# A change to a kernel

A Trainium2 kernel in Tile for eight cores. Each change is traced through the code before it is run; then its result is given, and at the end why.

## The inputs

From the reference program:

~~~python
D_MODEL = 1024
BATCH = 1
SEQ = 1024
DEPTH = 1
CHUNK = 64
EPS = 1e-6
D_FF = 2816
S5_WIDTH = D_MODEL
S5_GROUP = 16
S5_GROUPS = S5_WIDTH // S5_GROUP
S5_STATE = 64
D_INNER = 2 * D_MODEL
SSD_HEADDIM = 64
SSD_HEADS = D_INNER // SSD_HEADDIM
SSD_GROUPS = 8
SSD_HPG = SSD_HEADS // SSD_GROUPS
SSD_STATE = 128
CONV_K = 4
CONV_DIM = D_INNER + 2 * SSD_GROUPS * SSD_STATE
N_BRANCH = 2
IN_SPLITS = (S5_WIDTH, D_INNER, CONV_DIM, SSD_HEADS, N_BRANCH * D_MODEL)
D_IN = S5_WIDTH + D_INNER + CONV_DIM + SSD_HEADS + N_BRANCH * D_MODEL
kernel_name = "hybrid_s5_ssd_gated_macaron"
~~~

The reference program's inputs, by name, type and shape, before any split over the cores:

~~~text
x: bfloat16 [1, 1024, 1024]
ffn1_norm: bfloat16 [1, 1024]
ffn1_w_gate: bfloat16 [1, 1024, 2816]
ffn1_w_up: bfloat16 [1, 1024, 2816]
ffn1_w_down: bfloat16 [1, 2816, 1024]
mix_norm: bfloat16 [1, 1024]
w_in: bfloat16 [1, 1024, 9248]
conv_w: bfloat16 [1, 4, 4096]
conv_b: bfloat16 [1, 4096]
s5_A_re: bfloat16 [1, 64, 64]
s5_A_im: bfloat16 [1, 64, 64]
s5_log_dt: bfloat16 [1, 64]
s5_B_re: bfloat16 [1, 64, 64, 16]
s5_B_im: bfloat16 [1, 64, 64, 16]
s5_C_re: bfloat16 [1, 64, 16, 64]
s5_C_im: bfloat16 [1, 64, 16, 64]
s5_D: bfloat16 [1, 1024]
s5_w_glu: bfloat16 [1, 1024, 1024]
s5_b_glu: bfloat16 [1, 1024]
ssd_A_log: bfloat16 [1, 32]
ssd_dt_bias: bfloat16 [1, 32]
ssd_D: bfloat16 [1, 32]
ssd_norm: bfloat16 [1, 2048]
w_proj_s5: bfloat16 [1, 1024, 1024]
w_proj_ssd: bfloat16 [1, 2048, 1024]
b_gate: bfloat16 [1, 2048]
w_out: bfloat16 [1, 1024, 1024]
ffn2_norm: bfloat16 [1, 1024]
ffn2_w_gate: bfloat16 [1, 1024, 2816]
ffn2_w_up: bfloat16 [1, 1024, 2816]
ffn2_w_down: bfloat16 [1, 2816, 1024]
final_norm: bfloat16 [1024]
~~~

## The kernel

This version passes the check below. Parts that the changes do not touch are left out, as marked.

~~~python
import ml_dtypes
import numpy as np
import concourse.tile as tile
import concourse.bass as bass
from concourse import mybir
BF = mybir.dt.bfloat16
F32 = mybir.dt.float32
ACT = mybir.ActivationFunctionType
ALU = mybir.AluOpType
ALL = [list(range(8))]
W8 = ("core_a", "core_b", "hbm")
D = 1024
FF = 2816
EPS = 1e-6
MAGIC = 12582912.0
TWO_PI = 6.283185
def input_shard_spec():
    return {
        "ffn1_w_gate": (None, None, W8),
        "ffn1_w_up": (None, None, W8),
        "s5_A_re": (None, W8, None),
        "s5_A_im": (None, W8, None),
        "s5_log_dt": (None, W8),
        "s5_B_re": (None, W8, None, None),
        "s5_B_im": (None, W8, None, None),
        "s5_C_re": (None, W8, None, None),
        "s5_C_im": (None, W8, None, None),
        "s5_D": (None, W8),
        "ssd_D": (None, W8),
    }
def _consts():
    k = np.arange(128)
    ident = np.eye(128)
    tri = (k[:, None] <= k[None, :]).astype(np.float32)
    upper = (k[:, None] > k[None, :]).astype(np.float32)
    packed = np.concatenate([ident, tri, upper], axis=1).astype(ml_dtypes.bfloat16)
    kvec = np.repeat(np.arange(9)[None], 128, 0)
    cvec = np.repeat(np.arange(128)[None], 128, 0)
    g2 = np.stack([(k // 64 == 0), (k // 64 == 1)], 1)
    par = np.stack([((k // 16) % 2 == 0), ((k // 16) % 2 == 1)], 1)
    packf = np.concatenate([kvec, cvec, g2, par, tri], axis=1).astype(np.float32)
    return packed, packf
def kernel(tc: tile.TileContext, ins: dict, outs: list) -> None:
    nc = tc.nc
    pid = nc.partition_id()
# ... lines 46 to 48 left out
    win = ins["w_in"]
# ... lines 50 to 56 left out
    with sb_cm as sb, wp_cm as wp, wk_cm as wk, pa_cm as pa, pb_cm as pb, pt_cm as pt:
        def psA(name="psA", dtype=F32, n=512):
            return pa.tile([128, n], dtype, name=name, tag="A")
        def psS(name="psS", dtype=F32, n=512):
            return pa.tile([128, n], dtype, name=name, tag="S")
        def psT(name="psT", dtype=BF, n=1024):
            return pt.tile([128, n], dtype, name=name, tag="T")
        def psB(name="psB", n=512):
            return pb.tile([128, n], F32, name=name, tag="B")
        ea = ea_cm.__enter__()
        cb = sb.tile([128, 384], BF, name="cb")
        nc.scalar.dma_start(out=cb[:], in_=cb_d[:, :])
        n1rows = ea.tile([8, 128], BF, name="n1rows")
        nc.scalar.dma_start(out=n1rows[:], in_=ins["ffn1_norm"][0, :].rearrange("(k p) -> k p", p=128))
        def wraw(name):
            return wp.tile([128, 4096], BF, name=name, tag="w")
        junk = sb.tile([1, 1], F32, name="junk", bufs=1)
        hold = [None]
        def hold_loads(cc):
            with tc.issue_after(cc.last_trigger.ins):
                hold[0] = nc.gpsimd.memset(junk[:], 0.0).ins
        def held(dma):
            if hold[0] is not None:
                tc.add_manual_dep(dma.ins, hold[0].name, mybir.DependencyInfo(mybir.DependencyClass.Sync, mybir.DependencyReason.DATA), reason="loads behind the exchange")
        xa = []
        for b in range(8):
            if b % 4 == 0:
                xt4 = wraw("xa")
            xa.append(xt4[:, 1024 * (b % 4):1024 * (b % 4) + 1024])
            nc.sync.dma_start(out=xa[b], in_=ins["x"][0, 128 * b:128 * b + 128, :])
            if b == 1:
                G1 = wraw("G1")[:, 0:2816].rearrange("p (k c) -> p k c", k=8)
                nc.sync.dma_start(out=G1, in_=ins["ffn1_w_gate"][0].rearrange("(k p) c -> p k c", p=128))
            if b == 3:
                U1 = wraw("U1")[:, 0:2816].rearrange("p (k c) -> p k c", k=8)
                nc.sync.dma_start(out=U1, in_=ins["ffn1_w_up"][0].rearrange("(k p) c -> p k c", p=128))
        raw = ea.tile([128, 3, 4], BF, name="raw")
# ... lines 94 to 99 left out
        braw = ea.tile([128, 2, 4, 16], BF, name="braw")
        nc.sync.dma_start(out=braw[:, 0], in_=ins["s5_B_re"][0].rearrange("(q g) n m -> (g n) q m", g=2))
        nc.sync.dma_start(out=braw[:, 1], in_=ins["s5_B_im"][0].rearrange("(q g) n m -> (g n) q m", g=2))
        craw = ea.tile([128, 2, 64], BF, name="craw")
        nc.sync.dma_start(out=craw[:, 0], in_=ins["s5_C_re"][0].rearrange("g m n -> (g m) n"))
        nc.sync.dma_start(out=craw[:, 1], in_=ins["s5_C_im"][0].rearrange("g m n -> (g m) n"))
        cf = sb.tile([128, cf_np.shape[1]], F32, name="cf")
        nc.sync.dma_start(out=cf[:], in_=cf_d[:, :])
        kvec, cvec, g2m, parm, trif = cf[:, 0:9], cf[:, 9:137], cf[:, 137:139], cf[:, 139:141], cf[:, 141:269]
        ident, tri, upper = cb[:, 0:128], cb[:, 128:256], cb[:, 256:384]
        wdt = sb.tile([128, 8, 32], BF, name="wdt")
        nc.sync.dma_start(out=wdt[:], in_=win[0, :, 7168:7200].rearrange("(k p) c -> p k c", p=128))
        dtb = sb.tile([1, 32], BF, name="dtb")
        nc.sync.dma_start(out=dtb[:], in_=ins["ssd_dt_bias"][:, :])
        alog = sb.tile([128, 32], BF, name="alog")
        nc.sync.dma_start(out=alog[:], in_=ins["ssd_A_log"][0, :].partition_broadcast(128))
        dh = sb.tile([128, 4], BF, name="dh")
        nc.sync.dma_start(out=dh[:], in_=ins["ssd_D"][0, :].partition_broadcast(128))
        n1c = sb.tile([128, 8], F32, name="n1c")
# ... lines 119 to 121 left out
        v, g_ = nc.vector, nc.gpsimd
        mhalf = sb.tile([128, 1], F32, name="mhalf")
        nc.vector.memset(mhalf[:], -0.5)
        ones_f = sb.tile([128, 128], F32, name="ones_f")
        nc.vector.memset(ones_f[:], 1.0)
        ones_row = sb.tile([1, 128], BF, name="ones_row")
        nc.vector.memset(ones_row[:], 1.0)
        def rms_scale(src, n, name, sq):
            ss = sb.tile([128, 1], F32, name=name + "_ss")
            nc.scalar.activation(sq, src, ACT.Square, accum_out=ss[:])
            ms = sb.tile([128, 1], F32, name=name + "_ms")
            nc.vector.tensor_scalar(ms[:], ss[:], 1.0 / n, EPS, ALU.mult, ALU.add)
            r = sb.tile([128, 1], F32, name=name + "_r")
            nc.gpsimd.tensor_tensor(r[:], ms[:], mhalf[:], ALU.pow)
            return r
# ... lines 137 to 151 left out
        def norm_T(src, xb16, scale, name):
            jk = wk.tile([128, 512], BF, name=name + "_jk", tag="h", bufs=1)
            ss = sb.tile([128, 2], F32, name=name + "_ss")
            for h in range(2):
                hs = slice(512 * h, 512 * h + 512)
                nc.scalar.activation(jk[:], src[:, hs], ACT.Square, scale=D ** -0.5, accum_out=ss[:, h:h + 1])
            ms = sb.tile([128, 1], F32, name=name + "_ms")
            nc.vector.tensor_scalar(ms[:], ss[:, 0:1], ss[:, 1:2], EPS, ALU.add, ALU.add)
            r = sb.tile([128, 1], F32, name=name + "_r")
            nc.gpsimd.tensor_tensor(r[:], ms[:], mhalf[:], ALU.pow)
            dg = sb.tile([128, 128], BF, name=name + "_dg")
            nc.vector.tensor_scalar(dg[:], ident, r[:], None, ALU.mult)
            hT = sb.tile([128, 8, 128], BF, name=name + "_hT")
            ps = [psA(name + "_p"), psS(name + "_p")]
            for b in range(2):
                for k in range(4):
                    self_last[0] = nc.tensor.matmul(ps[b][:, 128 * k:128 * k + 128], xb16[:, 512 * b + 128 * k:512 * b + 128 * k + 128], dg[:], start=True, stop=True)
                view = ps[b][:].rearrange("p (k t) -> p k t", t=128)
                if b == 0:
                    nc.vector.tensor_tensor(hT[:, 0:4, :], view, scale[:, 0:4].unsqueeze(2).to_broadcast([128, 4, 128]), ALU.mult)
                else:
                    for k in range(4):
                        nc.scalar.activation(hT[:, 4 + k, :], view[:, k, :], ACT.Copy, scale=scale[:, 4 + k:5 + k])
            return hT
        def wtile(src, name):
            t = wp.tile([128, 4096], BF, name=name, tag="w")
            k, c = src.shape[1], src.shape[2]
            v = t[:, 0:k * c].rearrange("p (k c) -> p k c", k=k)
            held(nc.sync.dma_start(out=v, in_=src))
            return v
        def wcols(w2d, lo, n, name):
            return wtile(w2d[:, lo:lo + n].rearrange("(k p) c -> p k c", p=128), name)
        def wrows(w2d, lo, n, name):
            return wtile(w2d[lo:lo + n, :].rearrange("(k p) c -> p k c", p=128), name)
        def ffn(hT, pre, xres, xout):
            wg, wu, wd = ins[pre + "_w_gate"][0], ins[pre + "_w_up"][0], ins[pre + "_w_down"][0]
            acc = [psB(pre + "_acc") for h in range(2)]
            lo = 0
            while lo < FF:
                n = min(512, FF - lo)
                nf = n // 128
                G = wcols(wg, lo, n, pre + "_G")
                U = wcols(wu, lo, n, pre + "_U")
                Dn = wrows(wd, lo, n, pre + "_D")
                pg, pu = psA("pg"), psS("pu")
                for w, p in ((G, pg), (U, pu)):
                    for f in range(nf):
                        for k in range(8):
                            nc.tensor.matmul(p[:, f * 128:(f + 1) * 128], w[:, k, f * 128:(f + 1) * 128], hT[:, k, :], start=k == 0, stop=k == 7)
                sg = wk.tile([128, 512], BF, name="sg", tag="sg")
                nc.scalar.activation(sg[:, 0:n], pg[:, 0:n], ACT.Silu)
                a = wk.tile([128, 512], BF, name="a", tag="a", bufs=2)
                nc.vector.tensor_tensor(a[:, 0:n], pu[:, 0:n], sg[:, 0:n], ALU.mult)
                for f, h in ([(f, h) for f in range(nf) for h in range(2)] if lo + n < FF else [(f, h) for h in range(2) for f in range(nf)]):
                        nc.tensor.matmul(acc[h][:], a[:, f * 128:(f + 1) * 128], Dn[:, f, h * 512:(h + 1) * 512],
                                         start=(lo == 0 and f == 0), stop=(lo + n == FF and f == nf - 1))
                lo += n
            for h in range(2):
                hs = slice(512 * h, 512 * h + 512)
                nc.vector.scalar_tensor_tensor(xout[:, hs], acc[h][:], 0.5, xres[:, hs], ALU.mult, ALU.add)
        h1 = ea.tile([128, 8, 8, 128], BF, name="h1")
        ss1 = ea.tile([128, 8], F32, name="ss1")
        r1 = ea.tile([128, 8], F32, name="r1")
        for b in range(8):
            bs = slice(b, b + 1)
            xn = ea.tile([128, D], BF, name="xn", bufs=2)
            if b == 0:
                v.scalar_tensor_tensor(xn[:], xa[b], 1.0, xa[b], ALU.mult, ALU.mult, accum_out=ss1[:, bs])
            else:
                nc.scalar.activation(xn[:], xa[b], ACT.Square, accum_out=ss1[:, bs])
            nc.vector.tensor_scalar(ss1[:, bs], ss1[:, bs], 1.0 / D, EPS, ALU.mult, ALU.add)
            nc.gpsimd.tensor_tensor(r1[:, bs], ss1[:, bs], mhalf[:], ALU.pow)
            nc.vector.tensor_scalar(xn[:], xa[b], r1[:, bs], None, ALU.mult)
            p = psT("pxn")
            for k in range(8):
                nc.tensor.transpose(p[:, k * 128:(k + 1) * 128], xn[:, k * 128:(k + 1) * 128], ident)
            pvw = p[:].rearrange("p (k t) -> p k t", t=128)
            lastv = nc.vector.tensor_tensor(h1[:, 0:5, b, :], pvw[:, 0:5, :], n1c[:, 0:5].unsqueeze(2).to_broadcast([128, 5, 128]), ALU.mult)
            for k in range(5, 8):
                lasta = nc.scalar.activation(h1[:, k, b, :], pvw[:, k, :], ACT.Copy, scale=n1c[:, k:k + 1])
        with tc.issue_after(lastv.ins), tc.issue_after(lasta.ins):
            cdup = ea.tile([128, 2, 2, 64], BF, name="cdup")
# ... lines 234 to 236 left out
            cl = ea.tile([128, 2, 128], F32, name="cl")
# ... lines 238 to 242 left out
        xb = ea.tile([128, D], BF, name="xb")
        wd1 = ins["ffn1_w_down"][0].rearrange("(r q) c -> q r c", q=352)
        wdt_ = []
        wz = []
        def down_tile(i):
            j, rr = divmod(i, 2)
            m = 128 if j < 2 else 96
            dv = wraw("wd1")[:].rearrange("p (k c) -> p k c", k=4)
            held(nc.sync.dma_start(out=dv[0:m], in_=wd1[128 * j:128 * j + m, 4 * rr:4 * rr + 4, :]))
            wdt_.append(dv)
        def down_loads(j):
            if j == 0:
                down_tile(4)
                down_tile(5)
                held(nc.sync.dma_start(out=xb[:], in_=ins["x"][0, bass.ds(pid * 128, 128), :]))
            elif j == 1:
                for c in range(2):
                    wz.append(wcols(win[0], 1024 + 512 * c, 512, "wz"))
            else:
                for c in range(2, 4):
                    wz.append(wcols(win[0], 1024 + 512 * c, 512, "wz"))
        for i in range(4):
            down_tile(i)
        rows = ea.tile([128, 128], BF, name="rows")
# ... lines 267 to 281 left out
        for j in range(3):
            m = 128 if j < 2 else 96
            act = ea.tile([128, 8, 128], BF, name="act", bufs=2)
            nt = 2 if j == 0 else 4
            for s in range(0, 8, nt):
                n = nt * 128
                pg, pu = psA("pg"), psS("pu")
                for w, p in ((G1, pg), (U1, pu)):
                    for k in range(8):
                        nc.tensor.matmul(p[0:m, 0:n], w[:, k, 128 * j:128 * j + m], h1[:, k, s:s + nt, :].rearrange("p b t -> p (b t)"), start=k == 0, stop=k == 7)
                sg = wk.tile([128, 512], BF, name="sg", tag="sg")
                nc.scalar.activation(sg[0:m, 0:n], pg[0:m, 0:n], ACT.Silu)
                nc.vector.tensor_tensor(act[0:m, s:s + nt, :].rearrange("p b t -> p (b t)"), pu[0:m, 0:n], sg[0:m, 0:n], ALU.mult)
            rc = ea.tile([128, 8, 128], BF, name="arecv%d" % j)
            with tc.collective(replica_groups=ALL, shared_outs=[rc[0:m]], sems=1) as cc:
                inc = cc.remote_dma_broadcast_einops(rc[0:m], act[0:m], remote_sem=cc.sems[0], rearrange="R p S t -> S p R t")
                cc.wait_inc(cc.sems[0], inc, acquire=[rc[0:m]])
                hold_loads(cc)
            arecv.append(rc)
            down_loads(j)
        with tc.issue_after(lastv.ins), tc.issue_after(lasta.ins):
            prm = ea.tile([128, 3, 4], F32, name="prm")
            nc.vector.tensor_copy(prm[:], raw[:])
            lr, li = prm[:, 0, :], prm[:, 1, :]
            dts = ea.tile([128, 4], F32, name="dts")
            aneg = sb.tile([128, 32], F32, name="aneg")
            nc.scalar.activation(aneg[:], alog[:], ACT.Exp)
            nc.scalar.activation(dts[:], prm[:, 2, :], ACT.Exp)
            xx = ea.tile([128, 4], F32, name="xx")
            nc.vector.tensor_tensor(xx[:], lr, dts[:], ALU.mult)
            mag = ea.tile([128, 9, 4], F32, name="mag")
            kq = kvec.unsqueeze(2).to_broadcast([128, 9, 4])
            nc.vector.tensor_tensor(mag[:], kq, xx[:].unsqueeze(1).to_broadcast([128, 9, 4]), ALU.mult)
            nc.scalar.activation(mag[:], mag[:], ACT.Exp)
            def reduce_turns(t, tmp):
                nc.vector.tensor_scalar(tmp, t, MAGIC, None, ALU.add)
                nc.vector.tensor_scalar(tmp, tmp, MAGIC, None, ALU.subtract)
                nc.vector.tensor_tensor(t, t, tmp, ALU.subtract)
            f1 = ea.tile([128, 4], F32, name="f1")
            f1t = ea.tile([128, 4], F32, name="f1t")
# ... lines 322 to 324 left out
            ang = ea.tile([128, 19, 4], F32, name="ang")
            angt = ea.tile([128, 19, 4], F32, name="angt")
# ... lines 327 to 330 left out
            f8 = ea.tile([128, 4], F32, name="f8")
            nc.vector.tensor_copy(f8[:], ang[:, 8, :])
            rotS = sb.tile([128, 4, 128], F32, name="rotS")
            rotC = sb.tile([128, 4, 128], F32, name="rotC")
            rott = ea.tile([128, 4, 128], F32, name="rott", tag="t1")
# ... lines 336 to 339 left out
            xt2 = ea.tile([128, 4], F32, name="xt2")
            nc.scalar.activation(xt2[:], xx[:], ACT.Tanh, scale=0.5)
            sc = ea.tile([128, 19, 4], F32, name="sc")
# ... lines 343 to 345 left out
            AI = ea.tile([128, 9, 4], F32, name="AI")
            AR = ea.tile([128, 9, 4], F32, name="AR")
            NAI = ea.tile([128, 9, 4], F32, name="NAI")
# ... lines 349 to 351 left out
            rho = sb.tile([128, 4, 128], F32, name="rho")
            nc.vector.tensor_copy(rho[:], mag[:, 8, :].unsqueeze(2).to_broadcast([128, 4, 128]))
            nc.vector.memset(rho[:, :, 0:1], 0.0)
            sm = ea.tile([128, 8, 4], F32, name="sm")
            em, om, am, den, nr, ni, cr, ci = (sm[:, i, :] for i in range(8))
            tmp4 = ea.tile([128, 4], F32, name="tmp4")
# ... lines 358 to 377 left out
            bbar = ea.tile([128, 2, 4, 16], F32, name="bbar")
            bt = ea.tile([128, 4, 16], F32, name="bt")
# ... lines 380 to 386 left out
            bm = ea.tile([128, 2, 4, 2, 16], F32, name="bm")
            for g in range(2):
                v.tensor_scalar(bm[:, :, :, g, :].rearrange("p a q m -> p (a q) m"), bbar[:].rearrange("p a q m -> p (a q) m"), g2m[:, g:g + 1], None, ALU.mult)
            bmb = ea.tile([128, 2, 4, 32], BF, name="bmb")
            v.tensor_copy(bmb[:], bm[:].rearrange("p a q g m -> p a q (g m)"))
            big = [128, 9, 4, 32]
            bk = lambda a: a.unsqueeze(3).to_broadcast(big)
            cq = lambda i: cl[:, i].rearrange("p (q m) -> p q m", m=32).unsqueeze(1).to_broadcast(big)
            CA = sb.tile([128, 2, 9, 4, 32], BF, name="CA")
            t1 = ea.tile(big, F32, name="t1")
            t2 = ea.tile(big, F32, name="t2", bufs=2)
# ... lines 398 to 400 left out
            t3 = ea.tile(big, F32, name="t3", tag="t1")
            t4 = ea.tile(big, F32, name="t4", tag="t2", bufs=2)
# ... lines 403 to 405 left out
            X = ea.tile([128, 2, 8, 4, 32], BF, name="X")
# ... lines 407 to 409 left out
            for i, (s0, s1) in enumerate(((AR, NAI), (AI, AR))):
                t5 = ea.tile(big, F32, name="t5", tag="t1")
                t6 = ea.tile(big, F32, name="t6", tag="t2", bufs=2)
# ... lines 413 to 415 left out
            vec = sb.tile([128, 128], F32, name="vec")
# ... lines 417 to 420 left out
            bgluh = sb.tile([128, 8], F32, name="bgluh")
            nc.vector.tensor_scalar(bgluh[:], bglu, 0.5, None, ALU.mult)
            Ddiag = sb.tile([128, 128], BF, name="Ddiag")
            v.tensor_scalar(Ddiag[:], ident, vec[:, 48:49], None, ALU.mult)
            cwd = sb.tile([128, 4, 4, 128], BF, name="cwd")
# ... lines 426 to 429 left out
            DI = sb.tile([128, 4, 128], BF, name="DI")
            dhf = sb.tile([128, 4], F32, name="dhf")
# ... lines 432 to 434 left out
        x1 = sb.tile([128, D], F32, name="x1")
# ... lines 436 to 441 left out
        xbf = sb.tile([128, D], BF, name="xbf")
        for h in range(2):
            hs = slice(512 * h, 512 * h + 512)
            v.scalar_tensor_tensor(x1[:, hs], acc1[h][:], 0.5, xb[:, hs], ALU.mult, ALU.add)
            v.tensor_copy(xbf[:, hs], x1[:, hs])
        def wdyn(t, off, base, n):
            view = t[:, off:off + 8 * n].rearrange("p (k c) -> p k c", k=8)
            held(nc.sync.dma_start(out=view, in_=win[0, :, bass.ds(base + pid * n, n)].rearrange("(k p) c -> p k c", p=128)))
            return view
# ... lines 451 to 453 left out
        hT = norm_T(x1, xbf, nmc, "nm")
        with tc.issue_after(self_last[0].ins):
            Bp = sb.tile([128, 2, 8, 128], BF, name="Bp")
# ... lines 457 to 461 left out
            Kbd = sb.tile([128, 8, 128], BF, name="Kbd")
# ... lines 463 to 471 left out
        mi_cm = tc.sbuf_pool(name="mi", bufs=1, reuse_waits="tile")
        mi = mi_cm.__enter__()
        hall = mi.tile([128, 8, 8, 128], BF, name="hall")
# ... lines 475 to 478 left out
        dtf = sb.tile([128, 32], F32, name="dtf")
        nc.scalar.activation(dtf[:], pd[:], ACT.Softplus)
        dts_send = sb.tile([128, 8, 8], F32, name="dts_send")
        v.tensor_copy(dts_send[:, :, 0:4], dtf[:].rearrange("p (s h) -> p s h", h=4))
        v.scalar_tensor_tensor(dts_send[:, :, 4:8], dtf[:].rearrange("p (s h) -> p s h", h=4), -1.0, aneg[:].rearrange("p (s h) -> p s h", h=4), ALU.mult, ALU.mult)
        dtr = sb.tile([128, 8, 8], F32, name="dtr")
        with tc.collective(replica_groups=ALL, shared_outs=[hall[:], dtr[:]], sems=2) as cc:
            n0 = cc.remote_dma_broadcast_einops(hall[:], hT[:], remote_sem=cc.sems[0], repeat="R p k t -> S p R k t")
            n1 = cc.remote_dma_broadcast_einops(dtr[:], dts_send[:], remote_sem=cc.sems[1], rearrange="R p S f -> S p R f")
            cc.wait_inc(cc.sems[0], n0, acquire=[hall[:]])
            cc.wait_inc(cc.sems[1], n1, acquire=[dtr[:]])
            hold_loads(cc)
        bg = sb.tile([1, 2048], BF, name="bg", tag="yall")
        nc.scalar.dma_start(out=bg[:], in_=ins["b_gate"][:, :])
        zs = sb.tile([128, 2048], BF, name="zs")
        gt = sb.tile([128, 2048], BF, name="gt")
# ... lines 495 to 500 left out
        for c in range(4):
            w = wcols(win[0], 7200 + 512 * c, 512, "wgt")
            p = psA("pgt")[:]
            for k in range(8):
                nc.tensor.matmul(p, hT[:, k, :], w[:, k, :], start=k == 0, stop=False)
            nc.tensor.matmul(p, ones_row[:], bg[:, 512 * c:512 * c + 512], start=False, stop=True)
            th = wk.tile([128, 512], BF, name="th", tag="sg")
            nc.scalar.activation(th[:], p, ACT.Tanh, scale=0.5)
            v.tensor_scalar(gt[:, 512 * c:512 * c + 512], th[:], 0.5, 0.5, ALU.mult, ALU.add)
        def proj(w, lo, s):
            p = psA("pp")
            for k in range(8):
                nc.tensor.matmul(p[:].rearrange("p (r t) -> p r t", t=128), w[:, k, lo:lo + 128], hall[:, 4 * s:4 * s + 4, k, :], start=k == 0, stop=k == 7)
            return p
        uT = mi.tile([128, 1024], BF, name="uT")
# ... lines 516 to 520 left out
        s5t = lambda name, tag: mi.tile([128, 2, 4, 128], F32, name=name, tag=tag)
# ... lines 522 to 538 left out
        S = mi.tile([128, 2, 4, 129], BF, name="S")
# ... lines 540 to 550 left out
        pre = mi.tile([128, 4, 3 + 1024], BF, name="pre")
        v.memset(pre[:, :, 0:3], 0.0)
        post = mi.tile([128, 4, 1024], BF, name="post")
        def xbc(s):
            for b, (w, lo) in enumerate(((wx_, 0), (wx_, 128), (wB_, 0), (wC_, 0))):
                p = proj(w, lo, s)
                v.tensor_copy(pre[:, b, 3 + 512 * s:515 + 512 * s], p[:])
                p = psB("pcv")
                for t in range(4):
                    nc.tensor.matmul(p[:], cwd[:, b, t, :], pre[:, b, 512 * s + t:512 * s + t + 512], start=t == 0, stop=t == 3)
                nc.scalar.activation(post[:, b, 512 * s:512 * s + 512], p[:], ACT.Silu, bias=vec[:, 65 + b:66 + b])
        xbc(0)
        dA = mi.tile([128, 32], F32, name="dA")
        v.tensor_copy(dA[:].rearrange("p (r h) -> p r h", h=4), dtr[:, :, 4:8])
        dhi = mi.tile([128, 32], BF, name="dhi")
# ... lines 566 to 569 left out
        acum = mi.tile([128, 64], F32, name="acum")
        v.tensor_copy(acum[:], pq[:])
        ex = mi.tile([128, 3, 32], F32, name="ex")
# ... lines 573 to 575 left out
        dtw = mi.tile([128, 8, 4], F32, name="dtw")
        v.tensor_tensor(dtw[:], dtr[:, :, 0:4], ex[:, 0, :].rearrange("p (r h) -> p r h", h=4), ALU.mult)
        Eall = mi.tile([128, 8, 4, 128], BF, name="Eall")
        for c in range(8):
            rh = wk.tile([128, 4, 128], BF, name="rh", tag="a", bufs=2)
# ... lines 581 to 584 left out
        ysend = mi.tile([128, 8, 256], BF, name="ysend")
        hst = mi.tile([128, 256], F32, name="hst")
# ... lines 587 to 589 left out
        def ssd(c):
            cs = slice(128 * c, 128 * c + 128)
            px = psT("pxt")
            for b in range(3):
                nc.tensor.transpose(px[:, 128 * b:128 * b + 128], post[:, b, cs], ident)
            xt = wk.tile([128, 256], BF, name="xt")
            nc.scalar.copy(xt[:], px[:, 0:256])
            Bt = wk.tile([128, 128], BF, name="Bt")
            nc.scalar.copy(Bt[:], px[:, 256:384])
            xdt = wk.tile([128, 256], BF, name="xdt")
            h4 = lambda a: a.rearrange("p (h d) -> p h d", h=4)
            bc = lambda a: a.unsqueeze(2).to_broadcast([128, 4, 64])
            v.tensor_tensor(h4(xdt[:]), h4(px[:, 0:256]), bc(dtr[:, c, 0:4]), ALU.mult)
            xw = wk.tile([128, 256], BF, name="xw")
            g_.tensor_tensor(h4(xw[:]), h4(xt[:]), bc(dtw[:, c, :]), ALU.mult)
            pcb = psT("pcb", F32, 128)
            nc.tensor.matmul(pcb[:], post[:, 2, cs], post[:, 3, cs], start=True, stop=True)
            cbm = wk.tile([128, 128], BF, name="cbm")
            v.tensor_tensor(cbm[:], pcb[:], tri, ALU.mult)
            wT = wk.tile([128, 4, 128], BF, name="wT", tag="wT", bufs=2)
            v.tensor_tensor(wT[:], Eall[:, c], cbm[:].unsqueeze(1).to_broadcast([128, 4, 128]), ALU.mult)
            pyd = psS("pyd")
            for h in range(4):
                hs = slice(64 * h, 64 * h + 64)
                nc.tensor.matmul(pyd[:, hs], wT[:, h, :], xdt[:, hs], start=True, stop=False)
                nc.tensor.matmul(pyd[:, hs], DI[:, h, :], xt[:, hs], start=False, stop=True)
            if c == 0:
                nc.scalar.copy(ysend[:, c, :], pyd[:, 0:256])
            else:
                nc.tensor.matmul(pyd[:, 256:512], post[:, 3, cs], prevs[c - 1][:], start=True, stop=True)
                yd = wk.tile([128, 256], F32, name="yd")
                nc.scalar.copy(yd[:], pyd[:, 0:256])
                yo = wk.tile([128, 256], F32, name="yo")
                v.tensor_tensor(h4(yo[:]), h4(pyd[:, 256:512]), bc(ex[:, 1, 4 * c:4 * c + 4]), ALU.mult)
                g_.tensor_tensor(ysend[:, c, :], yo[:], yd[:], ALU.add)
            if c < 7:
                pst = psS("pst", n=256)
                nc.tensor.matmul(pst[:], Bt[:], xw[:], start=True, stop=True)
                if c == 0:
                    v.tensor_copy(hst[:], pst[:])
                else:
                    v.tensor_tensor(h4(hst[:]), h4(hst[:]), bc(ex[:, 2, 4 * c:4 * c + 4]), ALU.mult)
                    v.tensor_tensor(hst[:], hst[:], pst[:], ALU.add)
                prev = prevs[c] = wk.tile([128, 256], BF, name="prev")
                nc.scalar.copy(prev[:], hst[:])
# ... lines 635 to 637 left out
        gsend = mi.tile([128, 8, 128], BF, name="gsend")
        ut = uT[:].rearrange("p (c t) -> p t c", t=8)
        gs = gsend[:].rearrange("p r (c t) -> p t (r c)", t=8)
        for hf in range(2):
            py = psB("py")[:]
            o3 = py.rearrange("p (t c) -> p t c", t=4)
            nc.tensor.matmul(o3, Ddiag[:], ut[:, 4 * hf:4 * hf + 4, :], start=True, stop=False, skip_group_check=True)
            for d in range(4 * hf + 4):
                t0 = max(d, 4 * hf)
                nc.tensor.matmul(o3[:, t0 - 4 * hf:4, :], Kbd[:, d, :], ut[:, t0 - d:4 * hf + 4 - d, :], start=False, stop=False, skip_group_check=True)
            for t in range(4):
                for i in range(2):
                    for q in range(4):
                        nc.tensor.matmul(o3[32 * q:32 * q + 32, t, :], CA[:, i, 4 * hf + t + 1, q, :], S[:, i, q, 0:128],
                                         start=False, stop=(t == 3 and i == 1), skip_group_check=True)
            nc.scalar.activation(gs[:, 4 * hf:4 * hf + 4, :], o3, ACT.Gelu_apprx_tanh)
        gT = sb.tile([128, 8, 128], BF, name="gT")
        with tc.collective(replica_groups=ALL, shared_outs=[gT[:]], sems=1) as cc:
            n0 = cc.remote_dma_broadcast_einops(gT[:], gsend[:], remote_sem=cc.sems[0], rearrange="R p S t -> S p R t")
            cc.wait_inc(cc.sems[0], n0, acquire=[gT[:]])
        for c in range(4, 8):
            ssd(c)
        yall = sb.tile([128, 8, 256], BF, name="yall", tag="yall")
        with tc.collective(replica_groups=ALL, shared_outs=[yall[:]], sems=1) as cc:
            n0 = cc.remote_dma_broadcast_einops(yall[:], ysend[:], remote_sem=cc.sems[0], rearrange="R p S t -> S p R t")
            cc.wait_inc(cc.sems[0], n0, acquire=[yall[:]])
        mi_cm.__exit__(None, None, None)
        la_cm = tc.sbuf_pool(name="la", bufs=1, reuse_waits="tile")
        la = la_cm.__enter__()
        gl = la.tile([128, 8, 128], BF, name="gl")
        for c in range(2):
# ... lines 669 to 673 left out
            th = wk.tile([128, 4, 128], BF, name="thg", tag="sg")
# ... lines 675 to 678 left out
        m_s5 = la.tile([128, D], F32, name="m_s5")
# ... lines 680 to 685 left out
        yz = la.tile([128, 2048], BF, name="yz")
        v.tensor_tensor(yz[:], yall[:].rearrange("p a b -> p (a b)"), zs[:], ALU.mult)
        yjk = la.tile([128, 2048], BF, name="yjk")
        rs = rms_scale(yz[:], 2048, "ns", yjk[:])
        yT = la.tile([128, 16, 128], BF, name="yT")
# ... lines 691 to 698 left out
        m2_ = la.tile([128, D], F32, name="m2_")
        mrg = la.tile([128, D], BF, name="mrg")
        mT = la.tile([128, 8, 128], BF, name="mT")
# ... lines 702 to 713 left out
        x2 = x1
        x2b = la.tile([128, D], BF, name="x2b")
# ... lines 716 to 719 left out
        h2T = norm_T(x2, x2b, n2c, "n2")
        x3 = x1
        ffn(h2T, "ffn2", x2[:], x3)
        fin = la.tile([128, D], BF, name="fin")
        nc.scalar.dma_start(out=fin[:], in_=ins["final_norm"][:].partition_broadcast(128))
        ob = la.tile([128, D], BF, name="ob")
        ssf = sb.tile([128, 2], F32, name="ssf")
        xf = la.tile([128, D], F32, name="xf")
        for h in range(2):
            hs = slice(512 * h, 512 * h + 512)
            nc.scalar.activation(ob[:, hs], x3[:, hs], ACT.Square, scale=D ** -0.5, accum_out=ssf[:, h:h + 1])
            v.tensor_tensor(xf[:, hs], x3[:, hs], fin[:, hs], ALU.mult)
        msf = sb.tile([128, 1], F32, name="msf")
        v.tensor_scalar(msf[:], ssf[:, 0:1], ssf[:, 1:2], EPS, ALU.add, ALU.add)
        rf = sb.tile([128, 1], F32, name="rf")
        g_.tensor_tensor(rf[:], msf[:], mhalf[:], ALU.pow)
        v.tensor_scalar(ob[:, 0:640], xf[:, 0:640], rf[:], None, ALU.mult)
        nc.scalar.activation(ob[:, 640:1024], xf[:, 640:1024], ACT.Copy, scale=rf[:])
        oall = la.tile([128, 8, D], BF, name="oall")
        with tc.collective(replica_groups=ALL, shared_outs=[oall[:]], sems=1) as cc:
            n0 = cc.remote_dma_broadcast_einops(oall[:], ob[:], remote_sem=cc.sems[0], repeat="R p t -> S p R t")
            cc.wait_inc(cc.sems[0], n0, acquire=[oall[:]])
        nc.sync.dma_start(out=outs[0][0].rearrange("(r p) d -> p r d", p=128), in_=oall[:])
        la_cm.__exit__(None, None, None)
~~~

## The check

Each version is built for the chip and then run in the instruction-level simulator with its race detector on. The run must end, and the outputs must be finite and agree with the reference within bounds. A version can fail by a data race, a semaphore race, a deadlock, NaN or inf, wrong values, a read of memory that it has not written, or a refusal by the build. The simulator fills memory that was never written with NaN and refuses most reads of bytes that still belong to an earlier tile. Tile gives a tile its slot at its first write; tiles of one tag take their slots in the order in which the code first writes them, while other ready work may be reordered; a deadlock over slots is found when the kernel is built.

## Change 1, to the kernel above

~~~diff
--- before.py
+++ after.py
@@ -3,6 +3,7 @@
 import concourse.tile as tile
 import concourse.bass as bass
 from concourse import mybir
+from concourse.replica_groups import get_dma_mask_from_physical, logical_to_physical_core_id
 BF = mybir.dt.bfloat16
 F32 = mybir.dt.float32
 ACT = mybir.ActivationFunctionType
@@ -16,6 +17,7 @@
 TWO_PI = 6.283185
 def input_shard_spec():
     return {
+        "x": (None, W8, None),
         "ffn1_w_gate": (None, None, W8),
         "ffn1_w_up": (None, None, W8),
         "s5_A_re": (None, W8, None),
@@ -78,18 +80,12 @@
         def held(dma):
             if hold[0] is not None:
                 tc.add_manual_dep(dma.ins, hold[0].name, mybir.DependencyInfo(mybir.DependencyClass.Sync, mybir.DependencyReason.DATA), reason="loads behind the exchange")
-        xa = []
-        for b in range(8):
-            if b % 4 == 0:
-                xt4 = wraw("xa")
-            xa.append(xt4[:, 1024 * (b % 4):1024 * (b % 4) + 1024])
-            nc.sync.dma_start(out=xa[b], in_=ins["x"][0, 128 * b:128 * b + 128, :])
-            if b == 1:
-                G1 = wraw("G1")[:, 0:2816].rearrange("p (k c) -> p k c", k=8)
-                nc.sync.dma_start(out=G1, in_=ins["ffn1_w_gate"][0].rearrange("(k p) c -> p k c", p=128))
-            if b == 3:
-                U1 = wraw("U1")[:, 0:2816].rearrange("p (k c) -> p k c", k=8)
-                nc.sync.dma_start(out=U1, in_=ins["ffn1_w_up"][0].rearrange("(k p) c -> p k c", p=128))
+        xb = ea.tile([128, D], BF, name="xb")
+        nc.sync.dma_start(out=xb[:], in_=ins["x"][0])
+        G1 = wraw("G1")[:, 0:2816].rearrange("p (k c) -> p k c", k=8)
+        nc.sync.dma_start(out=G1, in_=ins["ffn1_w_gate"][0].rearrange("(k p) c -> p k c", p=128))
+        U1 = wraw("U1")[:, 0:2816].rearrange("p (k c) -> p k c", k=8)
+        nc.sync.dma_start(out=U1, in_=ins["ffn1_w_up"][0].rearrange("(k p) c -> p k c", p=128))
         raw = ea.tile([128, 3, 4], BF, name="raw")
         with nc.allow_non_contiguous_dma(reason="small parameters"):
             nc.sync.dma_start(out=raw[:, 0, :], in_=ins["s5_A_re"][0].rearrange("(q g) n -> (g n) q", g=2))
@@ -149,7 +145,8 @@
                     else:
                         nc.vector.tensor_tensor(o, view, scale[:, b + e:b + e + w].unsqueeze(2).to_broadcast([128, w, 128]), ALU.mult)
         self_last = [None]
-        def norm_T(src, xb16, scale, name):
+        evac = [None, None]
+        def norm_T(src, xb16, scale, name, pool):
             jk = wk.tile([128, 512], BF, name=name + "_jk", tag="h", bufs=1)
             ss = sb.tile([128, 2], F32, name=name + "_ss")
             for h in range(2):
@@ -161,17 +158,17 @@
             nc.gpsimd.tensor_tensor(r[:], ms[:], mhalf[:], ALU.pow)
             dg = sb.tile([128, 128], BF, name=name + "_dg")
             nc.vector.tensor_scalar(dg[:], ident, r[:], None, ALU.mult)
-            hT = sb.tile([128, 8, 128], BF, name=name + "_hT")
+            hT = pool.tile([128, 8, 128], BF, name=name + "_hT")
             ps = [psA(name + "_p"), psS(name + "_p")]
             for b in range(2):
                 for k in range(4):
                     self_last[0] = nc.tensor.matmul(ps[b][:, 128 * k:128 * k + 128], xb16[:, 512 * b + 128 * k:512 * b + 128 * k + 128], dg[:], start=True, stop=True)
                 view = ps[b][:].rearrange("p (k t) -> p k t", t=128)
                 if b == 0:
-                    nc.vector.tensor_tensor(hT[:, 0:4, :], view, scale[:, 0:4].unsqueeze(2).to_broadcast([128, 4, 128]), ALU.mult)
+                    evac[0] = nc.vector.tensor_tensor(hT[:, 0:4, :], view, scale[:, 0:4].unsqueeze(2).to_broadcast([128, 4, 128]), ALU.mult)
                 else:
                     for k in range(4):
-                        nc.scalar.activation(hT[:, 4 + k, :], view[:, k, :], ACT.Copy, scale=scale[:, 4 + k:5 + k])
+                        evac[1] = nc.scalar.activation(hT[:, 4 + k, :], view[:, k, :], ACT.Copy, scale=scale[:, 4 + k:5 + k])
             return hT
         def wtile(src, name):
             t = wp.tile([128, 4096], BF, name=name, tag="w")
@@ -209,26 +206,14 @@
             for h in range(2):
                 hs = slice(512 * h, 512 * h + 512)
                 nc.vector.scalar_tensor_tensor(xout[:, hs], acc[h][:], 0.5, xres[:, hs], ALU.mult, ALU.add)
-        h1 = ea.tile([128, 8, 8, 128], BF, name="h1")
-        ss1 = ea.tile([128, 8], F32, name="ss1")
-        r1 = ea.tile([128, 8], F32, name="r1")
-        for b in range(8):
-            bs = slice(b, b + 1)
-            xn = ea.tile([128, D], BF, name="xn", bufs=2)
-            if b == 0:
-                v.scalar_tensor_tensor(xn[:], xa[b], 1.0, xa[b], ALU.mult, ALU.mult, accum_out=ss1[:, bs])
-            else:
-                nc.scalar.activation(xn[:], xa[b], ACT.Square, accum_out=ss1[:, bs])
-            nc.vector.tensor_scalar(ss1[:, bs], ss1[:, bs], 1.0 / D, EPS, ALU.mult, ALU.add)
-            nc.gpsimd.tensor_tensor(r1[:, bs], ss1[:, bs], mhalf[:], ALU.pow)
-            nc.vector.tensor_scalar(xn[:], xa[b], r1[:, bs], None, ALU.mult)
-            p = psT("pxn")
-            for k in range(8):
-                nc.tensor.transpose(p[:, k * 128:(k + 1) * 128], xn[:, k * 128:(k + 1) * 128], ident)
-            pvw = p[:].rearrange("p (k t) -> p k t", t=128)
-            lastv = nc.vector.tensor_tensor(h1[:, 0:5, b, :], pvw[:, 0:5, :], n1c[:, 0:5].unsqueeze(2).to_broadcast([128, 5, 128]), ALU.mult)
-            for k in range(5, 8):
-                lasta = nc.scalar.activation(h1[:, k, b, :], pvw[:, k, :], ACT.Copy, scale=n1c[:, k:k + 1])
+        h1T = norm_T(xb, xb, n1c, "n1", ea)
+        lastv, lasta = evac
+        h1 = [ea.tile([128, 8, 4, 128], BF, name="h1_%d" % g) for g in range(2)]
+        with tc.collective(replica_groups=ALL, shared_outs=[h1[0][:], h1[1][:]], sems=2) as cc:
+            incs = [cc.remote_dma_broadcast_einops(h1[g][:], h1T[:, 4 * g:4 * g + 4, :], remote_sem=cc.sems[g], repeat="R p k t -> S p R k t") for g in range(2)]
+            for g in range(2):
+                cc.wait_inc(cc.sems[g], incs[g], acquire=[h1[g][:]])
+            hold_loads(cc)
         with tc.issue_after(lastv.ins), tc.issue_after(lasta.ins):
             cdup = ea.tile([128, 2, 2, 64], BF, name="cdup")
             for g in range(2):
@@ -240,7 +225,7 @@
             v.tensor_copy(cl[:, 0], pc[:, 0:128])
             v.tensor_scalar(cl[:, 1], pc[:, 128:256], -1.0, None, ALU.mult)
         arecv = []
-        xb = ea.tile([128, D], BF, name="xb")
+        after = []
         wd1 = ins["ffn1_w_down"][0].rearrange("(r q) c -> q r c", q=352)
         wdt_ = []
         wz = []
@@ -254,7 +239,6 @@
             if j == 0:
                 down_tile(4)
                 down_tile(5)
-                held(nc.sync.dma_start(out=xb[:], in_=ins["x"][0, bass.ds(pid * 128, 128), :]))
             elif j == 1:
                 for c in range(2):
                     wz.append(wcols(win[0], 1024 + 512 * c, 512, "wz"))
@@ -282,16 +266,18 @@
         for j in range(3):
             m = 128 if j < 2 else 96
             act = ea.tile([128, 8, 128], BF, name="act", bufs=2)
-            nt = 2 if j == 0 else 4
-            for s in range(0, 8, nt):
-                n = nt * 128
-                pg, pu = psA("pg"), psS("pu")
-                for w, p in ((G1, pg), (U1, pu)):
-                    for k in range(8):
-                        nc.tensor.matmul(p[0:m, 0:n], w[:, k, 128 * j:128 * j + m], h1[:, k, s:s + nt, :].rearrange("p b t -> p (b t)"), start=k == 0, stop=k == 7)
+            ps = [(psA("pg"), psS("pu")) for q in range(2)]
+            for g in ((0,), (1,)) if j == 0 else ((0, 1),):
+                for q in range(2):
+                    for w, p in ((G1, ps[q][0]), (U1, ps[q][1])):
+                        for k in [4 * gg + kk for gg in g for kk in range(4)]:
+                            nc.tensor.matmul(p[0:m, :].rearrange("p (r t) -> p r t", t=128), w[:, k, 128 * j:128 * j + m], h1[k // 4][:, 4 * q:4 * q + 4, k % 4, :], start=k == 0, stop=k == 7)
+            for q in range(2):
+                pg, pu = ps[q]
                 sg = wk.tile([128, 512], BF, name="sg", tag="sg")
-                nc.scalar.activation(sg[0:m, 0:n], pg[0:m, 0:n], ACT.Silu)
-                nc.vector.tensor_tensor(act[0:m, s:s + nt, :].rearrange("p b t -> p (b t)"), pu[0:m, 0:n], sg[0:m, 0:n], ALU.mult)
+                aj = nc.scalar.activation(sg[0:m, :], pg[0:m, :], ACT.Silu)
+                vj = nc.vector.tensor_tensor(act[0:m, 4 * q:4 * q + 4, :].rearrange("p b t -> p (b t)"), pu[0:m, :], sg[0:m, :], ALU.mult)
+            after.append((vj, aj))
             rc = ea.tile([128, 8, 128], BF, name="arecv%d" % j)
             with tc.collective(replica_groups=ALL, shared_outs=[rc[0:m]], sems=1) as cc:
                 inc = cc.remote_dma_broadcast_einops(rc[0:m], act[0:m], remote_sem=cc.sems[0], rearrange="R p S t -> S p R t")
@@ -299,7 +285,7 @@
                 hold_loads(cc)
             arecv.append(rc)
             down_loads(j)
-        with tc.issue_after(lastv.ins), tc.issue_after(lasta.ins):
+        with tc.issue_after(after[0][0].ins), tc.issue_after(after[0][1].ins):
             prm = ea.tile([128, 3, 4], F32, name="prm")
             nc.vector.tensor_copy(prm[:], raw[:])
             lr, li = prm[:, 0, :], prm[:, 1, :]
@@ -389,6 +375,7 @@
                 v.tensor_scalar(bm[:, :, :, g, :].rearrange("p a q m -> p (a q) m"), bbar[:].rearrange("p a q m -> p (a q) m"), g2m[:, g:g + 1], None, ALU.mult)
             bmb = ea.tile([128, 2, 4, 32], BF, name="bmb")
             v.tensor_copy(bmb[:], bm[:].rearrange("p a q g m -> p a q (g m)"))
+        with tc.issue_after(after[1][0].ins), tc.issue_after(after[1][1].ins):
             big = [128, 9, 4, 32]
             bk = lambda a: a.unsqueeze(3).to_broadcast(big)
             cq = lambda i: cl[:, i].rearrange("p (q m) -> p q m", m=32).unsqueeze(1).to_broadcast(big)
@@ -439,7 +426,7 @@
             m = 128 if j < 2 else 96
             nc.tensor.matmul(acc1[h][:], arecv[j][0:m, r, :], wdt_[2 * j + r // 4][0:m, r % 4, 512 * h:512 * h + 512],
                              start=(j == 0 and r == 0), stop=(j == 2 and r == 7))
-        xbf = sb.tile([128, D], BF, name="xbf")
+        xbf = ea.tile([128, D], BF, name="xbf")
         for h in range(2):
             hs = slice(512 * h, 512 * h + 512)
             v.scalar_tensor_tensor(x1[:, hs], acc1[h][:], 0.5, xb[:, hs], ALU.mult, ALU.add)
@@ -451,7 +438,7 @@
         wt0, wt1 = wraw("wux"), wraw("wBC")
         wu_, wx_ = wdyn(wt0, 0, 0, 128), wdyn(wt0, 1024, 3072, 256)
         wB_, wC_ = wdyn(wt1, 0, 5120, 128), wdyn(wt1, 1024, 6144, 128)
-        hT = norm_T(x1, xbf, nmc, "nm")
+        hT = norm_T(x1, xbf, nmc, "nm", sb)
         with tc.issue_after(self_last[0].ins):
             Bp = sb.tile([128, 2, 8, 128], BF, name="Bp")
             for i in range(2):
@@ -498,15 +485,6 @@
             for k in range(8):
                 nc.tensor.matmul(p[:], hT[:, k, :], w[:, k, :], start=k == 0, stop=k == 7)
             nc.scalar.activation(zs[:, 512 * c:512 * c + 512], p[:], ACT.Silu)
-        for c in range(4):
-            w = wcols(win[0], 7200 + 512 * c, 512, "wgt")
-            p = psA("pgt")[:]
-            for k in range(8):
-                nc.tensor.matmul(p, hT[:, k, :], w[:, k, :], start=k == 0, stop=False)
-            nc.tensor.matmul(p, ones_row[:], bg[:, 512 * c:512 * c + 512], start=False, stop=True)
-            th = wk.tile([128, 512], BF, name="th", tag="sg")
-            nc.scalar.activation(th[:], p, ACT.Tanh, scale=0.5)
-            v.tensor_scalar(gt[:, 512 * c:512 * c + 512], th[:], 0.5, 0.5, ALU.mult, ALU.add)
         def proj(w, lo, s):
             p = psA("pp")
             for k in range(8):
@@ -548,6 +526,15 @@
         q3 = lambda a: a.rearrange("p (q c) -> p q c", q=4)
         v.tensor_tensor(S[:, 0, :, 1:129], q3(n1_), q3(n2_), ALU.subtract)
         v.tensor_tensor(S[:, 1, :, 1:129], q3(n3_), q3(n4_), ALU.add)
+        for c in range(4):
+            w = wcols(win[0], 7200 + 512 * c, 512, "wgt")
+            p = psA("pgt")[:]
+            for k in range(8):
+                nc.tensor.matmul(p, hT[:, k, :], w[:, k, :], start=k == 0, stop=False)
+            nc.tensor.matmul(p, ones_row[:], bg[:, 512 * c:512 * c + 512], start=False, stop=True)
+            th = wk.tile([128, 512], BF, name="th", tag="sg")
+            nc.scalar.activation(th[:], p, ACT.Tanh, scale=0.5)
+            v.tensor_scalar(gt[:, 512 * c:512 * c + 512], th[:], 0.5, 0.5, ALU.mult, ALU.add)
         pre = mi.tile([128, 4, 3 + 1024], BF, name="pre")
         v.memset(pre[:, :, 0:3], 0.0)
         post = mi.tile([128, 4, 1024], BF, name="post")
@@ -582,6 +569,26 @@
             pse = psT("pse", F32, 512)
             nc.tensor.matmul(pse[:], upper, rh[:].rearrange("p h t -> p (h t)"), start=True, stop=True)
             nc.scalar.activation(Eall[:, c].rearrange("p h t -> p (h t)"), pse[:], ACT.Exp)
+        gsend = mi.tile([128, 8, 128], BF, name="gsend")
+        ut = uT[:].rearrange("p (c t) -> p t c", t=8)
+        gs = gsend[:].rearrange("p r (c t) -> p t (r c)", t=8)
+        for hf in range(2):
+            py = psB("py")[:]
+            o3 = py.rearrange("p (t c) -> p t c", t=4)
+            nc.tensor.matmul(o3, Ddiag[:], ut[:, 4 * hf:4 * hf + 4, :], start=True, stop=False, skip_group_check=True)
+            for d in range(4 * hf + 4):
+                t0 = max(d, 4 * hf)
+                nc.tensor.matmul(o3[:, t0 - 4 * hf:4, :], Kbd[:, d, :], ut[:, t0 - d:4 * hf + 4 - d, :], start=False, stop=False, skip_group_check=True)
+            for t in range(4):
+                for i in range(2):
+                    for q in range(4):
+                        nc.tensor.matmul(o3[32 * q:32 * q + 32, t, :], CA[:, i, 4 * hf + t + 1, q, :], S[:, i, q, 0:128],
+                                         start=False, stop=(t == 3 and i == 1), skip_group_check=True)
+            nc.scalar.activation(gs[:, 4 * hf:4 * hf + 4, :], o3, ACT.Gelu_apprx_tanh)
+        gT = sb.tile([128, 8, 128], BF, name="gT")
+        with tc.collective(replica_groups=ALL, shared_outs=[gT[:]], sems=1) as cc:
+            n0 = cc.remote_dma_broadcast_einops(gT[:], gsend[:], remote_sem=cc.sems[0], rearrange="R p S t -> S p R t")
+            cc.wait_inc(cc.sems[0], n0, acquire=[gT[:]])
         ysend = mi.tile([128, 8, 256], BF, name="ysend")
         hst = mi.tile([128, 256], F32, name="hst")
         prevs = {}
@@ -635,26 +642,6 @@
         for c in range(4):
             ssd(c)
         xbc(1)
-        gsend = mi.tile([128, 8, 128], BF, name="gsend")
-        ut = uT[:].rearrange("p (c t) -> p t c", t=8)
-        gs = gsend[:].rearrange("p r (c t) -> p t (r c)", t=8)
-        for hf in range(2):
-            py = psB("py")[:]
-            o3 = py.rearrange("p (t c) -> p t c", t=4)
-            nc.tensor.matmul(o3, Ddiag[:], ut[:, 4 * hf:4 * hf + 4, :], start=True, stop=False, skip_group_check=True)
-            for d in range(4 * hf + 4):
-                t0 = max(d, 4 * hf)
-                nc.tensor.matmul(o3[:, t0 - 4 * hf:4, :], Kbd[:, d, :], ut[:, t0 - d:4 * hf + 4 - d, :], start=False, stop=False, skip_group_check=True)
-            for t in range(4):
-                for i in range(2):
-                    for q in range(4):
-                        nc.tensor.matmul(o3[32 * q:32 * q + 32, t, :], CA[:, i, 4 * hf + t + 1, q, :], S[:, i, q, 0:128],
-                                         start=False, stop=(t == 3 and i == 1), skip_group_check=True)
-            nc.scalar.activation(gs[:, 4 * hf:4 * hf + 4, :], o3, ACT.Gelu_apprx_tanh)
-        gT = sb.tile([128, 8, 128], BF, name="gT")
-        with tc.collective(replica_groups=ALL, shared_outs=[gT[:]], sems=1) as cc:
-            n0 = cc.remote_dma_broadcast_einops(gT[:], gsend[:], remote_sem=cc.sems[0], rearrange="R p S t -> S p R t")
-            cc.wait_inc(cc.sems[0], n0, acquire=[gT[:]])
         for c in range(4, 8):
             ssd(c)
         yall = sb.tile([128, 8, 256], BF, name="yall", tag="yall")
@@ -717,27 +704,43 @@
             cs = slice(512 * c, 512 * c + 512)
             v.tensor_tensor(x2[:, cs], po[c][:], x1[:, cs], ALU.add)
             v.tensor_copy(x2b[:, cs], x2[:, cs])
-        h2T = norm_T(x2, x2b, n2c, "n2")
+        oall = la.tile([128, 8, D], BF, name="oall")
+        ob = oall[:, 0, :]
+        for r in range(1, 8):
+            g_.memset(oall[:, r, :], 0.0)
+        h2T = norm_T(x2, x2b, n2c, "n2", la)
         x3 = x1
         ffn(h2T, "ffn2", x2[:], x3)
         fin = la.tile([128, D], BF, name="fin")
         nc.scalar.dma_start(out=fin[:], in_=ins["final_norm"][:].partition_broadcast(128))
-        ob = la.tile([128, D], BF, name="ob")
+        osq = la.tile([128, 512], BF, name="osq")
         ssf = sb.tile([128, 2], F32, name="ssf")
         xf = la.tile([128, D], F32, name="xf")
+        msf = sb.tile([128, 1], F32, name="msf")
+        rf = sb.tile([128, 1], F32, name="rf")
         for h in range(2):
-            hs = slice(512 * h, 512 * h + 512)
-            nc.scalar.activation(ob[:, hs], x3[:, hs], ACT.Square, scale=D ** -0.5, accum_out=ssf[:, h:h + 1])
-            v.tensor_tensor(xf[:, hs], x3[:, hs], fin[:, hs], ALU.mult)
-        msf = sb.tile([128, 1], F32, name="msf")
+            nc.scalar.activation(osq[:], x3[:, 512 * h:512 * h + 512], ACT.Square, scale=D ** -0.5, accum_out=ssf[:, h:h + 1])
+        v.tensor_tensor(xf[:, 0:512], x3[:, 0:512], fin[:, 0:512], ALU.mult)
         v.tensor_scalar(msf[:], ssf[:, 0:1], ssf[:, 1:2], EPS, ALU.add, ALU.add)
-        rf = sb.tile([128, 1], F32, name="rf")
         g_.tensor_tensor(rf[:], msf[:], mhalf[:], ALU.pow)
+        v.tensor_tensor(xf[:, 512:1024], x3[:, 512:1024], fin[:, 512:1024], ALU.mult)
         v.tensor_scalar(ob[:, 0:640], xf[:, 0:640], rf[:], None, ALU.mult)
         nc.scalar.activation(ob[:, 640:1024], xf[:, 640:1024], ACT.Copy, scale=rf[:])
-        oall = la.tile([128, 8, D], BF, name="oall")
-        with tc.collective(replica_groups=ALL, shared_outs=[oall[:]], sems=1) as cc:
-            n0 = cc.remote_dma_broadcast_einops(oall[:], ob[:], remote_sem=cc.sems[0], repeat="R p t -> S p R t")
-            cc.wait_inc(cc.sems[0], n0, acquire=[oall[:]])
-        nc.sync.dma_start(out=outs[0][0].rearrange("(r p) d -> p r d", p=128), in_=oall[:])
+        parts = [oall[:, :, 256 * i:256 * i + 256] for i in range(4)]
+        with tc.collective(replica_groups=ALL, shared_outs=parts, sems=4) as cc:
+            for arm in tc.SwitchCoreId([mybir.EngineType.Pool], n=128):
+                rank = arm.logical % 8
+                base = arm.logical - rank
+                phys = [logical_to_physical_core_id(base + r, arm.node_id_4) for r in range(8)]
+                masks = [get_dma_mask_from_physical(p, phys[0]) for p in phys]
+                if rank == 0:
+                    cc.wait_entry_barrier(synchronizes=parts)
+                    for i in range(4):
+                        cc.wait_inc(cc.sems[i], sum(bin(m).count("1") for m in masks[1:]), acquire=[parts[i]])
+                else:
+                    for i in range(4):
+                        cc.remote_dma(parts[i][:, rank, :], parts[i][:, 0, :], remote_sem=cc.sems[i], pid=phys[0] % 8, routing_id=arm.pa.rid, dma_engine_mask=masks[rank])
+        o3 = outs[0][0].rearrange("(r p) d -> p r d", p=128)
+        for i in range(4):
+            nc.sync.dma_start(out=o3[:, :, 256 * i:256 * i + 256], in_=parts[i])
         la_cm.__exit__(None, None, None)
~~~

### Trace

1. Hunks in order.
- Imports `get_dma_mask_from_physical` and `logical_to_physical_core_id`.
- `"x": (None, W8, None)`: x arrives as one 128-row shard per core.
- The `xa` tiles (two slots of tag "w") go; `xb` is loaded once from `ins["x"][0]`; G1 and U1 follow.
- `evac` is added; `norm_T` gains `pool` and records its last vector and scalar evacuations.
- The eight-block norm loop becomes one `norm_T` into `h1T`, then an exchange into `h1[0]` and `h1[1]`, two semaphores, and `hold_loads`.
- The old `xb` tile and its load go; `after` appears.
- The up and gate loop opens two psA and two psS tiles together; for j=0 the k range is split.
- The S5 parameter block moves behind `after[0]`, its big tiles behind `after[1]`.
- `xbf` moves to ea, `nm_hT` stays in sb, `h2T` goes to la.
- The `wgt` loop moves behind the scan; the gsend block and gT exchange move ahead of `ssd`.
- The tail: `oall` early with seven memsets, `ob` is slot 0, and a four-part gather to rank 0 in place of a broadcast.

2. Is shard r the rows that pid r loaded before? The removed load was `bass.ds(pid * 128, 128)`. The ffn1 columns are sharded by the same W8, and `wd1` rows are indexed by r against `arecv[j][0:m, r, :]`, filled by R. The old output wrote block r of `oall` to rows 128r. Shard order, R and pid agree in those lines, so `xb` is [128, 1024] with the right rows.

3. `norm_T(xb, xb, n1c, "n1", ea)`: `jk` takes each half, `ss` gets two sums, r is [128,1]. The matmul has lhsT `xb` slice [token, d] and rhs diag(r), giving [d, token]; scale n1c is per d. `ident` comes from `cb` and `mhalf` is set above. `n1c` is filled in left-out lines 119 to 121, which the old loop also read afterwards. Each matmul is a closed group writing its own 128 columns with start=True; nothing accumulates across, so clearing the bank's bits does no harm.

4. Exchange: `h1T[:, 4g:4g+4, :]` is [128,4,128]; `h1[g]` is [128,8,4,128]; "R p k t -> S p R k t" has the shape relation of `hall`. Each half has its own semaphore, `incs[g]` against `cc.sems[g]`. Does the later read see both? `acquire=[h1[g][:]]` gives the matmuls their dependency. The trigger needs only `xb`, whose load is early on sync and not held, so holding `down_tile(0..3)` behind the memset makes no cycle.

5. j loop by hand. j=0, g=(0,): q=0 pg k 0..3, pu k 0..3, q=1 likewise; then g=(1,) k 4..7. start holds only at k=0, stop at k=7. Four groups are open at once; the Trainium skill's PSUM page says two open groups in one bank × quadrant cannot both use `first_mm`, but each tile here is 512 fp32, 2 KiB, a whole bank. At j=2, m=96 and columns are 256..351 of 352, in bounds. act columns 4q..4q+3 match ranks.

6. Do two A and two S slots exist? With one each, q=1 would wait for q=0. The pool lines are left out. `ffn` holds two B tiles; with tags A, S, B, T at two banks each the total is 8 banks. That fits, though it stays unproved.

7. Weight slots: G1, U1, six wd1, four wz, wux, wBC, then wgt. The order among these tiles is unchanged save that two xa tiles vanish. wgt takes slots that earlier tiles' readers release; those readers precede it. wux and wBC live to `xbc(1)` and are written before wgt. No slot depends on a later tile.

8. `issue_after(after[0]...)`: do any j-loop instructions need the parameter block? G1, U1, h1, act do not. CA, rho and the rest are read after the loop. The split keeps names in one function, and `t1`, `t2` order is unchanged. No cycle.

9. `xbf` in ea: read by `norm_T(..., "nm", sb)`, before `mi_cm`. Where ea exits is not shown; Bp and Kbd work follows norm_T and uses ea tiles `bmb` and `X`, so the exit should lie after. `bg` shares tag "yall" with `yall`: its last reader is now the moved wgt loop, still before the yall exchange, and the slot release follows that reader.

10. gsend early: reads uT, Kbd, CA, S and Ddiag. S columns 1:129 are written by the two `v.tensor_tensor` lines above, and uT is whole by then. `py` uses tag B twice, between `pcv` of xbc(0) and of xbc(1); each closes by Gelu. The start=True matmul covers all 512 columns of the bank on 128 partitions, and everything after accumulates. All cores move the exchange alike, so symmetric waits remain.

11. Space: sb loses xbf and n2_hT (4 KiB a partition); ea gains h1T and xbf, 4 KiB, and loses two xn, 4 KiB, h1 being 16 KiB both ways. la loses ob (2 KiB), gains osq (1 KiB) and h2T (2 KiB). Growth is nil.

12. Tail, who writes `oall`: `g_.memset(oall[:, r, :], 0.0)` for r=1..7 and `ob` columns 0..639 on VectorE, 640..1023 on ScalarE. So every byte is written on every core before the final sync DMAs, also on ranks 1..7 where nothing arrives. `osq` is written twice by ScalarE and is only scratch. xf halves are both written before either ob line reads them.

13. Can a sender's data land on rank 0 before its memset? Rank 0 calls `cc.wait_entry_barrier(synchronizes=parts)`; the sender arms print no barrier, only `cc.remote_dma`. Collectives have ready signals which peers wait for, so the send call should carry that wait, while rank 0, sending nothing, must ask for it by name. This rests on the builder. The receive count is the sum of set bits of masks 1..7; the sender passes `masks[rank]` computed from the same pair, so the counts match if each masked engine posts one, in line with the DMA page's account of one increment per participating engine. Four semaphores, one per part, keep the parts apart. Destination `parts[i][:, rank, :]` and source `parts[i][:, 0, :]` are both [128,256].

14. Ranks 1..7 write their own slot 0 and zeros to `outs`. If every core's output were compared, or all shared one buffer, the values would be wrong. Only rank 0 gathers; the zeros make the others finite, which fits a check that takes rank 0's output. The printed lines do not decide it.

15. Weighing: no certain fault was found. The riskiest new access is the remote write into rank 0's `oall` over the memset bytes, closed by the collective's entry barrier, and read only after `cc.wait_inc(... acquire=[parts[i]])`. Residual risks are the barrier on the sending side (race), the output of ranks 1..7 (wrong values) and the unseen bank counts (deadlock). The forecast is a pass.

Verdict before the run: it passes the check (chance of passing: 76 in 100).

### Result

The version passed the check.

## Why change 1 passed

A near version read memory that it had not written, or went out of bounds:

~~~text
concourse.bass_interp.WorkerFailure: Worker process crashed during simulation: 2 (exit code 1), 3 (exit code 1), 4 (exit code 1), 5 (exit code 1), 6 (exit code 1), 7 (exit code 1), 8 (exit code 1)
Worker 2 raised RuntimeError: Attempt to read data for sbuf tensor oall_2216 (id: 282) accessed memory that's potentially conflicting with
- t5_494 (line 398, id: 90)
- pre_900 (line 538, id: 131)
- post_902 (line 540, id: 132)
- dA_967 (line 550, 
~~~

From that version to this one (the hunks that bear on the fault; 2 others are left out):

~~~diff
--- before.py
+++ after.py
@@ -705,4 +705,8 @@
             v.tensor_tensor(x2[:, cs], po[c][:], x1[:, cs], ALU.add)
             v.tensor_copy(x2b[:, cs], x2[:, cs])
+        oall = la.tile([128, 8, D], BF, name="oall")
+        ob = oall[:, 0, :]
+        for r in range(1, 8):
+            g_.memset(oall[:, r, :], 0.0)
         h2T = norm_T(x2, x2b, n2c, "n2", la)
         x3 = x1
@@ -732,8 +735,12 @@
                 masks = [get_dma_mask_from_physical(p, phys[0]) for p in phys]
                 if rank == 0:
-                    cc.wait_entry_barrier(synchronizes=[oall[:]])
-                    cc.wait_inc(cc.sems[0], sum(bin(m).count("1") for m in masks[1:]), acquire=[oall[:]])
+                    cc.wait_entry_barrier(synchronizes=parts)
+                    for i in range(4):
+                        cc.wait_inc(cc.sems[i], sum(bin(m).count("1") for m in masks[1:]), acquire=[parts[i]])
                 else:
-                    cc.remote_dma(oall[:, rank, :], ob, remote_sem=cc.sems[0], pid=phys[0] % 8, routing_id=arm.pa.rid, dma_engine_mask=masks[rank])
-        nc.sync.dma_start(out=outs[0][0].rearrange("(r p) d -> p r d", p=128), in_=oall[:])
+                    for i in range(4):
+                        cc.remote_dma(parts[i][:, rank, :], parts[i][:, 0, :], remote_sem=cc.sems[i], pid=phys[0] % 8, routing_id=arm.pa.rid, dma_engine_mask=masks[rank])
+        o3 = outs[0][0].rearrange("(r p) d -> p r d", p=128)
+        for i in range(4):
+            nc.sync.dma_start(out=o3[:, :, 256 * i:256 * i + 256], in_=parts[i])
         la_cm.__exit__(None, None, None)
~~~

The weakest place is the final store. Every core runs `nc.sync.dma_start(out=o3[:, :, 256 * i:256 * i + 256], in_=parts[i])`, which reads all eight slots of `oall`, but only rank 0 receives anything. Ranks 1 to 7 write just slot 0, through `ob`. The line that keeps the read legal there is `g_.memset(oall[:, r, :], 0.0)` for r = 1 to 7, which writes the other seven slots on every core before the store.

The near version had no memset and stored `in_=oall[:]`. Its message names a read of `oall` conflicting with `t5`, `pre`, `post` and `dA`, earlier tiles whose bytes `oall` took over, and lists workers 2 to 8. Seven of eight cores failed; likely these are ranks 1 to 7 and worker 1 is rank 0, which the gather filled. The deciding rule comes from the message and the check's text: most reads of bytes never written under a tile's own name are refused.

On rank 0 the zeros must land before the peers' writes; the printed line that bears on this is `with tc.collective(replica_groups=ALL, shared_outs=parts, sems=4) as cc:`, though how a sender is made to wait is not printed. `cc.wait_inc(..., acquire=[parts[i]])` only announces the count; it is the later store of `parts[i]` that waits for it.

On a chip. No chip run of this version is shown, and a pass in the simulator leaves that open.

The trace in hindsight. Step 12 decided it: seven memsets plus slot 0 leave no byte of `oall` unwritten on any rank.

Step 4, "The trigger needs only `xb`", is false: the send reads `h1T`, which also needs `n1c` and `dg` made from `ident`; the printed load of `cb` is not held either. Step 11, "Growth is nil", is false for la: it loses 2 KiB and gains 1 + 2 KiB, so it grows by 1 KiB, while sb sheds about 4 KiB.

Step 10 names S columns 1:129 although the matmuls read 0:128; column 0's write is not printed. Steps 3, 6, 7, 9 and 10 lean on left-out lines (for step 7, the slot count of tag "w"), and step 13 guesses at the builder. The pass settles, for this check, the bank count, the senders' ordering, the receive counts and the zeros on ranks 1 to 7.

To carry over. When a broadcast becomes a gather to one rank but every core still stores the whole buffer, check on each non-receiving rank that every slot the store reads has been written under that tile's name.
